# A change to a kernel

A Trainium2 kernel in Tile. Each change is traced through the code before it is run; then its result is given, and at the end why.

## The inputs

From the reference program:

~~~python
D_MODEL = 1024
BATCH = 1
SEQ = 1024
DEPTH = 2
GRID_W = 64
CTX_LEN = 256
N_MIXERS = 2
RET_HEADS = 4
RET_QK_DIM = D_MODEL // RET_HEADS
RET_V_DIM = 2 * D_MODEL // RET_HEADS
RET_CHUNK = 128
DECAY_EXP_FWD = 5.0
DECAY_EXP_BWD = 5.5
ROPE_BASE = 10000.0
CONV_WIDTH = 3
FFN_HIDDEN = -(-8 * D_MODEL // (3 * 256)) * 256
N_RET_LAYERS = (DEPTH + N_MIXERS - 1) // N_MIXERS
N_CONV_LAYERS = DEPTH // N_MIXERS
EPS = 1e-6
kernel_name = "hybrid_retention_shortconv_dit"
_drawn_inputs = setup_inputs
def setup_inputs(seed: int = 0) -> dict:
    key = jax.random.key(seed)
    ks = jax.random.split(key, 20)
    D, F = D_MODEL, FFN_HIDDEN
    nrm = jax.random.normal
    f32 = jnp.float32
    return {
        "x": nrm(ks[0], (BATCH, SEQ, D), f32),
        "c": nrm(ks[1], (BATCH, D), f32),
        "ctx": nrm(ks[2], (BATCH, CTX_LEN, D), f32),
        "c_ctx": nrm(ks[3], (D,), f32),
        "ada_w": nrm(ks[4], (DEPTH, D, 6 * D), f32) * (0.5 * D ** -0.5),
        "ada_b": nrm(ks[5], (DEPTH, 6 * D), f32) * 0.02,
        "norm_mix": 1.0 + 0.02 * nrm(ks[6], (DEPTH, D), f32),
        "norm_ffn": 1.0 + 0.02 * nrm(ks[7], (DEPTH, D), f32),
        "ret_w_qkvg": nrm(ks[8], (N_RET_LAYERS, D, 6 * D), f32) * D ** -0.5,
        "ret_w_o": nrm(ks[9], (N_RET_LAYERS, 2 * D, D), f32) * (2 * D) ** -0.5,
        "conv_w_in": nrm(ks[10], (N_CONV_LAYERS, D, 3 * D), f32) * D ** -0.5,
        "conv_w": nrm(ks[11], (N_CONV_LAYERS, CONV_WIDTH, D), f32) * CONV_WIDTH ** -0.5,
        "conv_w_out": nrm(ks[12], (N_CONV_LAYERS, D, D), f32) * D ** -0.5,
        "ffn_w1": nrm(ks[13], (DEPTH, D, F), f32) * D ** -0.5,
        "ffn_w3": nrm(ks[14], (DEPTH, D, F), f32) * D ** -0.5,
        "ffn_w2": nrm(ks[15], (DEPTH, F, D), f32) * F ** -0.5,
        "final_norm": 1.0 + 0.02 * nrm(ks[16], (D,), f32),
    }
def setup_inputs(seed=0):
    import zlib
    import numpy as np
    out = dict(_drawn_inputs(seed))
    spreads = {}
    factors = {'norm_mix': 3.885, 'norm_ffn': 6.457, 'final_norm': 2.85}
    for name, (base, spread) in spreads.items():
        noise = np.random.default_rng([zlib.crc32(name.encode()), seed]).standard_normal(out[name].shape)
        drawn = base * np.exp(spread * noise) if base else spread * noise
        out[name] = __import__('jax').numpy.asarray(drawn.astype(out[name].dtype))
    for name, factor in factors.items():
        out[name] = (out[name] * factor).astype(out[name].dtype)
    return out
~~~

## The kernel

This version passes the check below. Parts that the changes do not touch are left out, as marked.

~~~python
from collections import deque
from contextlib import ExitStack
import numpy as np
import concourse.bass as bass
import concourse.tile as tile
from concourse import mybir
from concourse._compat import with_exitstack
from concourse.masks import make_identity
F32 = mybir.dt.float32
F32R = mybir.dt.float32r
I32 = mybir.dt.int32
AF = mybir.ActivationFunctionType
ALU = mybir.AluOpType
P = 128
D = 1024
T = 1024
CTX = 256
TB = 512
NTB = T // TB
KT = D // P
HEADS = 4
DK = 256
DV = 512
NCH = T // P
NCX = CTX // P
FH = 2816
FT = FH // P
EPS = 1e-6
OT = HEADS * DV // P
ADA = ((0, 2), (0, 4), (0, 3), (0, 5), (1, 1), (1, 0), (1, 2), (1, 4), (1, 3), (1, 5))
C_ADAB = 0
C_NMIX = 96
C_NFFN = 112
C_FIN = 128
C_CONV = 136
N_COLS = 160
N_UNITS = 38
N_EXTRA = 6
N_TILES = 12
W_AHEAD = 8
G_AHEAD = 3
ADA_EARLY = 42
ADA_AT = 36
@with_exitstack
def hybrid_kernel(ctx: ExitStack, tc: tile.TileContext, a: dict):
    nc = tc.nc
    const = ctx.enter_context(tc.tile_pool(name="const", bufs=1))
    up = ctx.enter_context(tc.tile_pool(name="up", bufs=N_UNITS))
    tp = ctx.enter_context(tc.tile_pool(name="tp", bufs=N_TILES))
    sm = ctx.enter_context(tc.tile_pool(name="sm", bufs=4))
    dr = ctx.enter_context(tc.tile_pool(name="dr", bufs=1, space=bass.MemoryType.DRAM))
    pp = ctx.enter_context(
        tc.tile_pool(name="pp", bufs=8, space=bass.MemoryType.PSUM, reuse_waits="tile")
    )
    def unit():
        return up.tile([P, 2, 512], F32R, tag="u", name="u")
    def raw():
        return up.tile([P, 1024], F32, tag="u", name="raw")
    def ttile():
        return tp.tile([P, 512], F32, tag="t", name="tt")
    first_phase = ExitStack()
    extra = {"e": first_phase.enter_context(tc.tile_pool(name="ep", bufs=N_EXTRA))}
    def raw2():
        return extra["e"].tile([P, 1024], F32, tag="e", name="raw2")
    def next_phase():
        first_phase.close()
        extra["l"] = ctx.enter_context(tc.tile_pool(name="lp", bufs=2 * N_EXTRA))
    def ttile2():
        return extra["l"].tile([P, 512], F32, tag="l", name="t2")
    def bank():
        return pp.tile([P, 512], F32, tag="p", name="ps")
    cols = const.tile([P, N_COLS], F32, name="cols")
    nc.sync.dma_start(cols, a["cols"])
    cc = const.tile([P, KT, 2], F32, name="cc")
    nc.sync.dma_start(cc, a["cc"])
    sc = const.tile([P, KT, 2], F32, name="sc")
    nc.scalar.activation(sc, cc, AF.Silu)
    ident = const.tile([P, P], F32, name="ident")
    make_identity(nc, ident)
    ones = const.tile([P, P], F32, name="ones")
    nc.vector.memset(ones, 1.0)
    hooks = deque()
    def nothing():
        pass
    def unit_done(n=1):
        for _ in range(n):
            if hooks:
                work = hooks.popleft()
                work()
                if work is nothing:
                    return
    def flush():
        while hooks:
            hooks.popleft()()
    def split(dst_hi, dst_lo, src, negative=False):
        if negative:
            nc.scalar.activation(dst_hi, src, AF.Copy, scale=-1.0)
            nc.vector.scalar_tensor_tensor(
                dst_lo, src, -1.0, dst_hi.bitcast(F32), op0=ALU.mult, op1=ALU.subtract
            )
        else:
            nc.scalar.copy(dst_hi, src)
            nc.vector.tensor_sub(dst_lo, src, dst_hi.bitcast(F32))
    def mm3(ps, w_hi, w_lo, x_hi, x_lo, first, last, group=True):
        kw = {} if group else {"skip_group_check": True}
        nc.tensor.matmul(ps, w_hi, x_lo, start=first, stop=False, **kw)
        nc.tensor.matmul(ps, w_lo, x_hi, start=False, stop=False, **kw)
        nc.tensor.matmul(ps, w_hi, x_hi, start=False, stop=last, **kw)
    def rsqrt(dst, v, n):
        s = sm.tile([P, 8], I32, tag="rs_i", name="rs_i")
        nc.vector.tensor_scalar(
            s[:, :n], v.bitcast(I32), 1, None, op0=ALU.logical_shift_right
        )
        nc.vector.tensor_scalar(
            dst.bitcast(I32), s[:, :n], -1, 1597463007, op0=ALU.mult, op1=ALU.add
        )
        for _ in range(3):
            u = sm.tile([P, 8], F32, tag="rs_u", name="rs_u")
            nc.vector.tensor_tensor(u[:, :n], dst, dst, op=ALU.mult)
            nc.vector.scalar_tensor_tensor(
                u[:, :n], u[:, :n], -0.5, v, op0=ALU.mult, op1=ALU.mult
            )
            nc.vector.scalar_tensor_tensor(
                dst, u[:, :n], 1.5, dst, op0=ALU.add, op1=ALU.mult
            )
    def to_scale(s, gain):
        nc.vector.scalar_tensor_tensor(s, s, 1.0, gain, op0=ALU.add, op1=ALU.mult)
    def ada_raw(b):
        out = []
        for half in range(2):
            r = raw()
            nc.sync.dma_start(r, a["ada_w"][b, :, half * 1024 : (half + 1) * 1024])
            out += [r[:, k * 256 : (k + 1) * 256] for k in range(4)]
        return out
    mods = {k: const.tile([P, KT], F32, name=f"ada_{k[0]}_{k[1]}") for k in ADA}
    gains = {(0, 4): C_NFFN, (1, 1): C_NMIX + 8, (1, 4): C_NFFN + 8}
    c_row = const.tile([P, D], F32, name="c_row")
    ada_w, ada_sums = {}, {}
    def ada_load(t):
        if t < ADA_EARLY:
            r = raw()
            ada_w[t] = [r[:, :512], r[:, 512:]]
            nc.sync.dma_start(r, a["ada_t"][t])
        elif t < len(ADA) * KT:
            ada_w[t] = [ttile2(), ttile2()]
            for e in range(2):
                nc.sync.dma_start(ada_w[t][e], a["ada_t"][t][:, e * 512 : (e + 1) * 512])
    def ada_start():
        nc.sync.dma_start(c_row, a["c_row"].to_broadcast([P, D]))
        nc.scalar.activation(c_row, c_row, AF.Silu)
        ada_load(0)
        ada_load(1)
    def ada_next():
        if not ada_w:
            return
        t = min(ada_w)
        if not ADA_EARLY - 2 <= t < ADA_EARLY:
            ada_load(t + 2)
        w = ada_w.pop(t)
        (i, n), ct = ADA[t // KT], t % KT
        if ct == 0:
            ada_sums[i, n] = sm.tile([P, 2, KT], F32, tag="ada", name="ada")
        sums = ada_sums[i, n]
        for e in range(2):
            k = slice(e * 512, (e + 1) * 512)
            nc.vector.scalar_tensor_tensor(
                w[e], w[e], 1.0, c_row[:, k], op0=ALU.mult, op1=ALU.mult,
                accum_out=sums[:, e, ct : ct + 1],
            )
        if ct == KT - 1:
            out = mods[i, n]
            o = C_ADAB + i * 48 + n * 8
            nc.vector.tensor_add(out, sums[:, 0], sums[:, 1])
            nc.vector.tensor_add(out, out, cols[:, o : o + KT])
            if (i, n) in gains:
                to_scale(out, cols[:, gains[i, n] : gains[i, n] + KT])
    def until(ready):
        while not ready():
            hooks.popleft()()
    def urgent(work):
        hooks.extendleft(reversed(work))
    def ada_both(i, chunk, mid=nothing):
# ... lines 183 to 201 left out
        out = const.tile([P, KT, 2], F32, name=f"adab_{i}_{chunk}")
        o = C_ADAB + i * 48 + chunk * 8
        nc.vector.tensor_tensor(
            out, cps[:, : 2 * KT].rearrange("p (k v) -> p k v", v=2),
            cols[:, o : o + 8].unsqueeze(2).to_broadcast([P, KT, 2]), op=ALU.add,
        )
        return out
    def sq_add(acc, h, first, n=512, eng=nc.vector):
        if first:
            nc.scalar.activation(acc[:, :n], h, AF.Square)
        else:
            s = ttile()
            nc.scalar.activation(s[:, :n], h, AF.Square)
            eng.tensor_tensor(acc[:, :n], acc[:, :n], s[:, :n], op=ALU.add)
    def rstd(acc, nb, ps):
        for j in range(nb):
# ... lines 218 to 221 left out
        v = sm.tile([P, 8], F32, tag="rs_v", name="rs_v")
        nc.vector.tensor_scalar(
            v[:, :nb], ps[:, :nb], 1.0 / D, EPS, op0=ALU.mult, op1=ALU.add
        )
        y = sm.tile([P, 8], F32, tag="rs_y", name="rs_y")
        rsqrt(y[:, :nb], v[:, :nb], nb)
        return y
    def rstd_diag(acc, n):
        nb = n // P
        y = rstd(acc, nb, bank())
        dg = ttile()
        for j in range(nb):
            nc.vector.tensor_scalar(
                dg[:, j * P : (j + 1) * P], ident, y[:, j : j + 1], None, op0=ALU.mult
            )
        return dg
    def spread(dg, n):
        rb = bank()
        nc.tensor.matmul(rb[:, :n], ones, dg[:, :n], start=True, stop=True)
        return rb
    def grouped(steps, n):
        def run(i):
            for step in steps[i : i + n]:
                step()
        return [lambda i=i: run(i) for i in range(0, len(steps), n)]
    def in_parts(src):
        u = unit()
        split(u[:, 0], u[:, 1], src)
        return u
    S_X = {1: (0, 0), 2: (1, 0), 3: (1, 1)}
    S_ALL = range(1, 8)
    S_AHEAD = 4
    def x_parts(xc, n, kt, t):
        u = unit()
        split(u[:, 0], u[:, 1], t)
        xc[n][kt] = u
    def x_sums(xc, b, kt):
        x11, x12, x21, x22 = (b[kt + 4 * i, j] for i in range(2) for j in range(2))
        def step(n, dst, p, q):
            nc.vector.tensor_sub(dst, p, q)
            x_parts(xc, n, kt, dst)
        def seven():
            nc.vector.tensor_sub(x21, x21, x12)
            step(7, x12, x12, x11)
        return {
            5: lambda: step(5, x12, x12, x11),
            6: lambda: step(6, x12, x22, x12),
            7: seven,
            4: lambda: x_parts(xc, 4, kt, x21),
        }
    S_BATCH = (1, 2, 5, 6, 7, 3, 4)
    def winograd(xc, blocks, alloc=raw, order=(0, 1), also=nothing, batch=0):
        seq = [(p, n) for n in S_BATCH for p in range(batch)]
        steady = len(seq)
        seq += [(batch, 2), (batch, 1)]
        for p in range(batch, len(blocks)):
            seq += [(p, 5), (p, 6), (p + 1, 2), (p, 7), (p + 1, 1), (p, 4), (p, 3)]
        seq = [(p, n) for p, n in seq if p < len(blocks)]
        raws, ws = {}, {}
        def load(p, j):
            if p < len(blocks):
                r = alloc()
                src = blocks[p][0]
                nc.sync.dma_start(r, src[:, j * 1024 : (j + 1) * 1024])
                if p < batch and j:
                    nc.gpsimd.dma_start(r[:, :512], src[:, 1536:], accum_op=ALU.add)
                raws[p] = [*raws.get(p, ()), r[:, :512], r[:, 512:]]
        def loads_with(i):
            p, n = seq[i]
            if i < steady:
                if n == 2:
                    load(p, 1)
                if n == 4 and p < 2:
                    load(batch, p)
                return
            if n == (1 if alloc is raw else 5):
                load(p + 1, 0)
            if n == 5:
                load(p + 1, 1)
        def weight(i):
            if i < len(seq):
                p, n = seq[i]
                loads_with(i)
                wa, wb, wc, wd = (raws[p] + [None, None])[:4]
                src = {1: wa, 2: wb, 3: wb, 4: wd, 5: wc, 6: wc, 7: wa}[n]
                if n == 5 and i >= steady:
                    nc.vector.tensor_add(wc, wc, wd)
                elif n == 6:
                    nc.vector.tensor_sub(wc, wc, wa)
                elif n == 7:
                    nc.vector.tensor_sub(wa, wd, wc)
                elif n == 3:
                    nc.vector.tensor_sub(wb, wb, wc)
                    raws[p][:2] = None, None
                if n == (4 if i < steady else 3):
                    del raws[p]
                u = unit()
                split(u[:, 0], u[:, 1], src, batch and n in (2, 4, 5))
                ws[i] = u
        def loads():
            load(0, 0)
            if not batch:
                load(0, 1)
            for p in range(1, batch):
                load(p, 0)
        ahead = [loads] + [lambda i=i: weight(i) for i in range(S_AHEAD)]
        return ahead, lambda *tail: winograd_products(
            xc, blocks, tail, seq, ws, weight, order, also, steady
        )
    def winograd_products(xc, blocks, tail, seq, ws, weight, order, also, steady):
        banks, m = {}, {}
        for i, (p, n) in enumerate(seq):
            consume = blocks[p][1]
            if i == len(seq) - tail[0]:
                tail[1]()
            until(lambda: i in ws and len(xc[n]) == 4)
            weight(i + S_AHEAD)
            first = n in (1, 2, 5)
            where = p, {2: "b", 5: "c", 3: "c"}.get(n, "a")
            if first:
                banks[where] = bank()
            ps, w = banks[where], ws.pop(i)
            for kt in range(4):
                c = slice(kt * P, (kt + 1) * P)
                x = xc[n][kt]
                mm3(
                    ps, w[:, 0, c], w[:, 1, c], x[:, 0], x[:, 1],
                    first and kt == 0, kt == 3, False,
                )
            two, one = (2, 1) if i >= steady else (1, 2)
            if n in (two, 6, 7):
                m[p, n] = ttile()
                nc.scalar.copy(m[p, n], ps)
            if n == one:
                t = m.pop((p, two))
                nc.vector.tensor_add(t, t, ps)
                consume(0, order[0], t, True)
            if n == 7:
                t = m.pop((p, 7))
                nc.vector.tensor_add(t, t, banks[p, "c"])
                consume(1, order[1], t, True)
# ... lines 363 to 368 left out
            also()
            unit_done(2 if i < steady and n in (1, 2) else 1)
    def spilled(name, *counts, shape=(P, 512)):
        if not counts:
            return dr.tile(list(shape), F32, name=name)
        return [spilled(f"{name}_{i}", *counts[1:], shape=shape) for i in range(counts[0])]
    def parts_d(name, *counts):
        return spilled(name, *counts, shape=(P, 2, 512))
    def store_parts(dst, src, own):
        hi, lo = ttile().bitcast(F32R), (src if own else ttile()).bitcast(F32R)
        nc.scalar.copy(hi, src)
        nc.vector.tensor_sub(lo, src, hi.bitcast(F32))
        nc.gpsimd.dma_start(dst[:, 0], hi.bitcast(F32))
        nc.gpsimd.dma_start(dst[:, 1], lo.bitcast(F32))
# ... lines 383 to 392 left out
    def piece(src):
        out = []
        for e in range(2):
            r = raw2()
            nc.sync.dma_start(r, src[:, e * 1024 : (e + 1) * 1024])
            out += [r[:, :512], r[:, 512:]]
        return out
# ... lines 400 to 409 left out
    ctx_blocks = [a["w_kc"][0, j] for j in range(2)]
    ctx_blocks += [a["w_v"][h // 2, h % 2] for h in range(HEADS)]
    c_raws, c_ws = {}, {}
    def ctx_load(n):
        if n < 2 * len(ctx_blocks):
            c_raws[n] = piece(ctx_blocks[n // 2][n % 2])
    def ctx_weight(b, kt):
        if b < len(ctx_blocks):
            c_ws[b, kt] = in_parts(c_raws[2 * b + kt // 4][kt % 4])
    def middle():
        rb = spread(box["dg"], CTX)
        for kt, h in enumerate(ch):
            nc.vector.scalar_tensor_tensor(
                h, h, s1[:, kt, 1:2], rb[:, :CTX], op0=ALU.mult, op1=ALU.mult
            )
        ctx_load(0)
        ctx_load(1)
        for kt in range(4):
            ctx_weight(0, kt)
    sh1 = ada_both(0, 0, middle)
    ac = {}
    for kt, h in enumerate(ch):
# ... lines 432 to 436 left out
        nc.vector.scalar_tensor_tensor(
            ac[kt][:, 1], h, sh, ac[kt][:, 0].bitcast(F32), op0=ALU.add, op1=ALU.subtract
        )
    xr = [raw() for _ in range(KT)]
    xt = {(kt, tb): xr[kt][:, tb * TB : (tb + 1) * TB] for kt in range(KT) for tb in range(NTB)}
    xc = {n: {} for n in S_ALL}
    def load_x(tb):
        for kt in range(KT):
            nc.sync.dma_start(xt[kt, tb], a["xT"][kt, tb])
    def x_hooks(tb):
        box = {}
        def sq(k2):
            if k2 == 0:
                box["acc"] = ttile()
            for kt in (2 * k2, 2 * k2 + 1):
                sq_add(box["acc"], xt[kt, tb], kt == 0, TB, nc.gpsimd)
        def diag():
            box["dg"] = rstd_diag(box["acc"], TB)
        def mod(k2):
            if k2 == 0:
                box["rb"] = spread(box["dg"], TB)
            for kt in (2 * k2, 2 * k2 + 1):
                h = xt[kt, tb]
                nc.vector.scalar_tensor_tensor(
                    h, h, s1[:, kt, 0:1], box["rb"], op0=ALU.mult, op1=ALU.mult
                )
                nc.scalar.activation(h, h, AF.Identity, bias=sh1[:, kt, 0:1])
        return (
            [lambda k2=k2: sq(k2) for k2 in range(4)],
            [nothing, diag, nothing, nothing] + [lambda k2=k2: mod(k2) for k2 in range(4)],
        )
    x_made = {}
    def x_operand(n, kt):
        if n in S_X:
            i, j = S_X[n]
            x_parts(xc, n, kt, xt[kt + 4 * i, j])
            return
        if kt not in x_made:
            x_made[kt] = x_sums(xc, xt, kt)
        x_made[kt][n]()
    def operand_hooks(n):
        return [lambda kt=kt: x_operand(n, kt) for kt in range(4)]
    kdec = const.tile([P, HEADS, NCH + NCX, 2], F32, name="kdec")
    nc.scalar.dma_start(kdec, a["kdec"])
    odec = const.tile([P, HEADS, 2], F32, name="odec")
# ... lines 482 to 488 left out
    ss = [sm.tile([P, NCH], F32, name=f"ss{h}", bufs=1) for h in range(HEADS)]
    ys = [sm.tile([P, NCH], F32, name=f"ys{h}", bufs=1) for h in range(HEADS)]
    def chunk(n, d):
        return NCH + n if n < NCX else (n - NCX if d == 0 else NCH + NCX - 1 - n)
    def get(key, src):
        if key not in loaded:
            t = ttile2() if key[0] in roomy else ttile()
            nc.sync.dma_start(t, src)
            loaded[key] = t
    def load_update(h, n, d, keys=True):
        c = chunk(n, d)
        if keys:
            get(("k", h, c // 2, d), k_d[h][c // 2])
        if h < 2 or c >= NCH:
            get(("v", h, c), v_d[h][c])
    def load_read(h, n, d):
        if d == 0:
            load_update(h, n, d, False)
    def value(h, c):
        if (h, c) not in vs:
            v = loaded["v", h, c]
            t = unit()
            nc.scalar.copy(t[:, 0], v)
            nc.gpsimd.tensor_sub(t[:, 1], v, t[:, 0].bitcast(F32))
            vs[h, c] = t
    def prepare_update(h, n, d):
        c = chunk(n, d)
        k = loaded["k", h, c // 2, d][:, (c % 2) * DK : (c % 2 + 1) * DK]
        kd = kdec[:, h, c, d : d + 1]
        pool, tag = (up, "u") if h == 0 and n <= NCX else (tp, "t")
        t = pool.tile([P, 2, DK], F32R, tag=tag, name="kh")
        nc.scalar.activation(t[:, 0], k, AF.Copy, scale=kd)
        nc.vector.scalar_tensor_tensor(
            t[:, 1], k, kd, t[:, 0].bitcast(F32), op0=ALU.mult, op1=ALU.subtract
        )
        kh[h, n, d] = t
        value(h, c)
    def prepare_read(h, n, d):
        if d == 0:
            value(h, chunk(n, d))
    def load_parts(src):
        t = unit()
        nc.sync.dma_start(t.bitcast(F32), src)
        return t
    def load_value(h, n, d):
        c = chunk(n, d)
        if h >= 2 and c < NCH and (h, c) not in vs:
            vs[h, c] = load_parts(vp_d[h - 2][c])
    def load_queries(h, n, d):
        c = chunk(n, d)
        if (h, c // 4) not in qh:
            qh[h, c // 4] = [load_parts(q_d[h][m][c // 4]) for m in range(2)]
        if d == 0:
            load_value(h, n, d)
            if (h, c // 4) not in sh:
                sh[h, c // 4] = load_parts(s_d[h][c // 4])
    def update(h, n, d):
# ... lines 546 to 565 left out
    def read(h, n, d):
# ... lines 567 to 570 left out
        for m in range(2):
            mm3(
                ops, q[m][:, 0, t0], q[m][:, 1, t0],
                s_hl[d][m][:, 0], s_hl[d][m][:, 1], m == 0, m == 1 and d == 1,
            )
        if d == 0:
            v, s = vs[h, c], sh[h, c // 4]
            mm3(ops, s[:, 0, t0], s[:, 1, t0], v[:, 0], v[:, 1], False, True)
        od = odec[:, h, d : d + 1]
        if (h, c) not in part:
            ob = ttile2()
            nc.scalar.activation(ob, ops, AF.Copy, scale=od)
            part[h, c] = ob
            return
        o = part[h, c]
        nc.vector.scalar_tensor_tensor(o, ops, od, o, op0=ALU.mult, op1=ALU.add)
        sq = ttile()
        nc.scalar.activation(sq, o, AF.Square, accum_out=ss[h][:, c : c + 1])
    def rms(h):
        vv = sm.tile([P, 8], F32, tag="rs_v", name="rs_v")
        nc.vector.tensor_scalar(vv, ss[h], 1.0 / DV, EPS, op0=ALU.mult, op1=ALU.add)
        rsqrt(ys[h], vv, NCH)
    def gate(h, c):
        if c < NCH:
            gt = ttile()
            nc.sync.dma_start(gt, g_d[h][c])
            gates[h, c] = gt
# ... lines 598 to 611 left out
    def o_finish():
        while o_late:
            o_late.pop()()
    def o_place(h, c):
# ... lines 616 to 623 left out
        def part(*k):
            return o_parts[p, *k, c4 // 2]
        def store(dst, src):
            if c4 % 2:
                nc.gpsimd.dma_start(dst[:, c4 - 1 : c4 + 1].rearrange("p c x -> p (c x)"), src)
        def late():
            if j == 0:
                store(og_d[h][0], part(i, 0))
            elif i == 0:
                t1 = part(0, 0)
                nc.vector.tensor_sub(t1[:, e], og, t1[:, e])
# ... lines 635 to 653 left out
    def ahead(i, on_read, on_update, d):
        if i < len(seq):
            if seq[i][0] is not None:
                on_read(*seq[i][0], d)
            for u in seq[i][1]:
                on_update(*u, d)
    roomy = ["v", "k"]
    def start():
        for i in range(3):
            for d in range(2):
                ahead(i, load_read, load_update, d)
        for d in range(2):
            ahead(0, prepare_read, prepare_update, d)
        roomy.remove("k")
    def ctx_out(b, t, ps):
        out = ttile()
        nc.scalar.copy(out, ps)
        if b >= 2:
            nc.scalar.dma_start(v_d[b - 2][NCH + t], out)
            return
        for e in range(2):
            nc.scalar.dma_start(
                k_d[2 * b + e][NCH // 2][:, t * DK : (t + 1) * DK], out[:, e * DK : (e + 1) * DK]
            )
    def ctx_layer(tail):
        load_x(0)
        ctx_load(2)
        load_x(1)
        for kt in range(4, KT):
            ctx_weight(0, kt)
        for b in range(len(ctx_blocks)):
            ps = [bank() for _ in range(NCX)]
            if b == len(ctx_blocks) - 1:
                urgent(tail)
            for kt in range(KT):
                if kt % 4 == 0:
                    ctx_load(2 * b + 3 + kt // 4)
                ctx_weight(b + 1, kt)
                w = c_ws.pop((b, kt))
                for t in range(NCX):
                    x = ac[kt][:, :, t * P : (t + 1) * P]
                    mm3(ps[t], x[:, 0], x[:, 1], w[:, 0], w[:, 1], kt == 0, kt == KT - 1)
                if kt % 2 == 1:
                    unit_done(2 if b > 1 and kt % 4 == 1 else 1)
            for t in range(NCX):
                ctx_out(b, t, ps[t])
    T_ORDER = (2, 1, 5, 6, 7, 4, 3)
    T_PIECE = {2: ("12",), 1: ("11",), 5: ("21", "22")}
    def by_tokens(blocks):
        seq = [(p, n) for p in range(len(blocks)) for n in T_ORDER]
        raws, ws = {}, {}
        def load_piece(p, name):
            raws[p, name] = piece(blocks[p][0][int(name[0]) - 1, int(name[1]) - 1])
        def load(i):
            if i < len(seq):
                p, n = seq[i]
                for name in T_PIECE.get(n, ()):
                    load_piece(p, name)
            if 2 <= i < len(seq) + 2 and seq[i - 2][1] == 6:
                load_piece(seq[i - 2][0], "12")
        def weight(i, kt):
            if i < len(seq):
                p, n = seq[i]
                wa, wb, wc, wd = (
                    raws[p, k][kt] if (p, k) in raws else None for k in ("11", "12", "21", "22")
                )
                src = {1: wa, 2: wb, 3: wb, 4: wd, 5: wc, 6: wc}.get(n)
                if n == 5:
                    nc.vector.tensor_add(wc, wc, wd)
                elif n == 6:
                    nc.vector.tensor_sub(wc, wc, wa)
                elif n == 7:
                    src = ttile()
                    nc.vector.tensor_sub(src, wd, wc)
                elif n == 3:
                    nc.vector.tensor_sub(wb, wb, wc)
                ws[i, kt] = in_parts(src)
        def loads():
            load(0)
            load(1)
        ahead = [loads] + [lambda kt=kt: weight(0, kt) for kt in range(4)]
        return ahead, lambda at={}: by_tokens_products(blocks, seq, ws, load, weight, at)
    def by_tokens_products(blocks, seq, ws, load, weight, at):
        banks, m = {}, {}
        for i, (p, n) in enumerate(seq):
            if i in at:
                at[i]()
            load(i + 2)
            until(lambda: len(xc[n]) == 4 and len(ws) >= 4)
            consume = blocks[p][1]
            w = [ws.pop((i, kt)) for kt in range(4)]
            for t in range(4):
# ... lines 746 to 751 left out
                for kt in range(4):
                    x = xc[n][kt][:, :, t * P : (t + 1) * P]
                    mm3(
                        ps, x[:, 0], x[:, 1], w[kt][:, 0], w[kt][:, 1],
                        first and kt == 0, kt == 3, False,
                    )
                if n in (2, 6, 7):
# ... lines 759 to 773 left out
    def turned(h, c0, k2):
        ps = bank()
        for e in range(2):
            for m in range(2):
                o = e * DK + m * P
                nc.tensor.transpose(ps[:, o : o + P], k2[m][:, e * P : (e + 1) * P], ident)
        t = ttile()
        nc.scalar.copy(t, ps)
        nc.scalar.dma_start(k_d[h][c0 // 2], t)
# ... lines 783 to 797 left out
    rope = {}
    def load_rope():
        rope["t"] = [raw(), raw()]
        for e in range(2):
            nc.scalar.dma_start(rope["t"][e], a["rope"][:, e])
        mask_t = ttile()
        nc.scalar.dma_start(mask_t, a["mask"])
        rope["mask"] = mask_t.rearrange("p (h i) -> p h i", h=HEADS)
    def rotary(alloc, done):
        early = {}
        def consume(j, tb, ps, own):
            if tb not in early:
                early[tb] = ps
                return
# ... lines 812 to 814 left out
            r, c = alloc(), ttile()
            out = [r[:, :TB], r[:, TB:]]
            nc.gpsimd.tensor_tensor(out[0], x, first, op=ALU.mult)
            nc.gpsimd.tensor_tensor(x, x, other, op=ALU.mult)
            nc.vector.tensor_tensor(c, ps, sin if j else cos, op=ALU.mult)
            nc.vector.tensor_tensor(out[1], ps, cos if j else sin, op=ALU.mult)
            def sums():
                if j:
                    nc.vector.tensor_sub(out[0], out[0], c)
                else:
                    nc.vector.tensor_sub(out[0], c, out[0])
                nc.vector.tensor_add(out[1], out[1], x)
                done(tb, out)
            urgent([nothing, sums])
        return consume
    def head_blocks(h):
        qs = {}
        def queries(tb, out):
            qs[tb] = out
            for m in range(2):
                store_parts(q_d[h][m][tb], out[m], False)
        def keys(tb, ks):
            def both():
                for e in range(2):
                    turned(h, tb * 4 + e * 2, [k[:, e * 2 * P : (e + 1) * 2 * P] for k in ks])
            hooks.extend([lambda: scores(h, tb, qs[tb], ks), both])
        return [
            (a["w_q"][h], rotary(raw2, queries)),
            (a["w_k"][h], rotary(raw, keys)),
        ]
    def valued(p):
        def consume(j, c, ps, own):
            if p:
                store_parts(vp_d[j][c], ps, own)
                return
            t = ps
            if not own:
                t = ttile()
                nc.scalar.copy(t, ps)
            nc.scalar.dma_start(v_d[j][c], t)
        return consume
    def gated(p):
        def consume(j, c, ps, own):
            t = ps if own else ttile()
            nc.scalar.activation(t, ps, AF.Silu)
            nc.scalar.dma_start(g_d[2 * p + j][c], t)
        return consume
    (sq0, mod0), (sq1, mod1) = x_hooks(0), x_hooks(1)
    hooks.extend(sq0 + mod0)
    for f, g in zip(sq1, operand_hooks(2)):
        hooks.extend([f, g])
    hooks.extend(operand_hooks(1) + mod1)
    for n in T_ORDER[2:]:
        hooks.extend(operand_hooks(n))
    v_ahead, v_products = by_tokens(
        [(a["w_v"][p], valued(p), ada_next if p else nothing) for p in range(2)]
    )
    qk_ahead, qk_products = winograd(
        xc, [x for h in range(HEADS) for x in head_blocks(h)], raw2
    )
    g_ahead, g_products = by_tokens([(a["w_g"][p], gated(p), ada_next) for p in range(2)])
    last = 2 * len(T_ORDER) - 1
    def close():
        next_phase()
        start()
    ctx_layer(v_ahead)
    hooks.append(ada_start)
    v_products({last - 1: load_rope, last: lambda: urgent(qk_ahead)})
    mask = rope["mask"]
    qk_products(S_AHEAD + 1, lambda: urgent(g_ahead))
    rope.clear()
    g_products({last: close})
    H = {}
    D_OUT = {1: (0, 0), 5: (1, 1), 6: (0, 1), 3: (0, 1), 7: (1, 1), 2: (0, 0), 4: (1, 0)}
    D_AHEAD = 3
    TOKENS = slice(0, TB)
    LATER = slice(0, TB // 2), slice(TB // 2, TB)
    D_LOADS = 3
    D_FIRST = (1, 5, 6)
    def down(src, nh, w, gate, residual, order, consume, then=(), last=False):
        seq = [(n, i) for n in (1, 5, 6, 3, 7, 4, 2) for i in range(nh)]
        wr, ws, xl, xs, accs = {}, {}, {}, {}, {}
        def w_load(k, half):
            if k not in wr:
                wr[k] = raw()
            c = slice(half * 512, (half + 1) * 512)
            nc.sync.dma_start(wr[k][:, c], w[k][:, c])
        def w_add(i):
            nc.gpsimd.dma_start(wr[i][:, 512:], w[nh + i][:, 512:], accum_op=ALU.add)
        loaded = [0]
        def x_loads(end, must=False):
            while loaded[0] < min(end, len(seq)):
                m = loaded[0]
                if src(*seq[m]) is None:
                    if not must:
                        return
                    until(lambda: src(*seq[m]) is not None)
                xl[m] = ttile()
                dst, x = xl[m], src(*seq[m])
                if len(x.shape) == 3:
                    dst = dst.rearrange("p (c t) -> p c t", c=4)
                nc.sync.dma_start(dst, x)
                loaded[0] += 1
        def operands(m):
            x_loads(m + 1, True)
            x_loads(m + 1 + D_LOADS)
            if m >= len(seq):
                return
            n, i = seq[m]
            xs[m] = in_parts(xl.pop(m))
            wa, wc = wr[i][:, :512], wr[i][:, 512:]
            if n != 1:
                wb, wd = wr[nh + i][:, :512], wr[nh + i][:, 512:]
            if n == 6:
                nc.vector.tensor_sub(wc, wc, wa)
            if n in (3, 7):
                t = ttile()
                nc.vector.tensor_sub(t, wb if n == 3 else wd, wc)
            else:
                t = wa if n == 1 else {5: wc, 6: wc, 2: wb, 4: wd}[n]
            ws[m] = in_parts(t)
        def load_h():
            for kt in range(4, KT):
                H[kt, order[0]] = ttile2()
                nc.sync.dma_start(H[kt, order[0]], residual(kt, order[0]))
        def update(n, kt, tb, ps, t):
            g = gate[:, kt : kt + 1]
            if n in D_FIRST:
                h = H[kt, tb] = ttile() if n == 1 else ttile2()
                nc.scalar.activation(h, ps, AF.Copy, scale=g)
                nc.gpsimd.dma_start(h, residual(kt, tb), accum_op=ALU.add)
            else:
                h, ps = H[kt, tb][:, t], ps[:, t]
                nc.vector.scalar_tensor_tensor(h, ps, g, h, op0=ALU.mult, op1=ALU.add)
        def norm_steps(tb):
            box = {}
            def diag():
                box["dg"] = rstd_diag(accs[tb], TB)
            def bank_of(i, step):
                if i == 0:
                    box["rb"] = spread(box["dg"], TB)
                step(box["rb"])
            return [diag, nothing] + [lambda i=i, f=f: bank_of(i, f) for i, f in enumerate(consume(tb))]
        def complete(kt, tb, t):
            h = H[kt, tb]
            if tb not in accs:
                accs[tb] = ttile()
                nc.scalar.activation(accs[tb], h, AF.Square)
            else:
                sq_add(accs[tb][:, t], h[:, t], False, t.stop - t.start)
            if not last:
                nc.scalar.dma_start(h_d[kt][tb], h)
        ahead = [lambda i=i: w_load(i, 0) for i in range(nh)]
        ahead[3:3] = [lambda: x_loads(D_LOADS)]
        ahead += [lambda m=m: operands(m) for m in range(D_AHEAD)]
        def step(ps, c, w, x, t, first, end):
            k = slice(c * P, (c + 1) * P)
            mm3(ps[:, t], w[:, 0, k], w[:, 1, k], x[:, 0, t], x[:, 1, t], first, end, False)
        def run():
            banks, kept = {}, []
            def finished(n, c, ps, t):
                j, r = D_OUT[n]
                kt, tb = 4 * j + c, order[r]
                update(n, kt, tb, ps, t)
                if n in (3, 7, 2, 4):
                    complete(kt, tb, t)
                if last and n in (2, 4):
                    result_tile(kt, t)
            for m, (n, i) in enumerate(seq):
                which = "A" if n in (1, 6, 7, 4) else "B"
                if i == 0:
                    if n == 7:
                        load_h()
                    if n == 5:
                        until(lambda: src(2, nh - 1) is not None)
                    if n in (1, 5, 2):
                        banks[which] = [bank() for _ in range(4)]
                    if n == 4:
                        hooks.extend(then[:1])
                        hooks.extend(norm_steps(order[1]))
                        hooks.extend(then[1:])
                    if n == 2 and last:
                        hooks.extend(
                            lambda kt=kt: result_turn(kt, LATER[0]) for kt in range(4, KT)
# ... lines 999 to 1008 left out
                t = TOKENS
                if last and n == 2:
                    kept.append((w, x))
                    t = LATER[0]
                for c in range(4):
                    step(banks[which][c], c, w, x, t, n in (1, 5, 2) and i == 0, i == nh - 1)
                if i == nh - 1:
                    for c in range(4):
                        finished(n, c, banks[which][c], t)
                unit_done(2 if n in (1, 2, 4) or nh == 4 else 1)
            if last:
                flush()
                acc = accs[order[0]]
# ... lines 1022 to 1043 left out
    def h_of(kt, tb):
        return h_d[kt][tb]
    def x_steps(n_pairs):
        parts, have = {}, set()
        def put(n, pr, t):
            (nc.scalar if n < 4 else nc.gpsimd).dma_start(x_d[n - 1][pr], t)
            have.add((n, pr))
        def take(pr, i, j, t):
            parts[pr, i, j] = t
            if (i, j) != (0, 1):
                put({(0, 0): 1, (1, 0): 2, (1, 1): 3}[i, j], pr, t)
            if all((pr, i, j) in parts for i in range(2) for j in range(2)):
                x11, x12, x21, x22 = (parts.pop((pr, i, j)) for i in range(2) for j in range(2))
                t2, t4 = [], []
                def one():
                    nc.vector.tensor_sub(x12, x12, x11)
                    put(5, pr, x12)
                    t2.append(ttile2())
                    nc.vector.tensor_sub(t2[0], x22, x12)
                    put(6, pr, t2[0])
                def two():
                    nc.vector.tensor_sub(x11, t2[0], x11)
                    put(7, pr, x11)
                    t4.append(ttile2())
                    nc.vector.tensor_sub(t4[0], x21, t2[0])
                    put(4, pr, t4[0])
                hooks.extend([nothing] * (4 if pr == 0 else 0) + [one, two])
        return take, lambda n, pr: x_d[n - 1][pr] if (n, pr) in have else None
    def modulator(up, s, sh):
        xc, _, _, order = up
        box = {}
        def one(kt, tb, rb):
            i, j = kt // 4, order.index(tb)
            h, k = H[kt, tb], slice(kt, kt + 1)
            nc.vector.scalar_tensor_tensor(h, h, s[:, k], rb, op0=ALU.mult, op1=ALU.mult)
            if i == j:
                nc.scalar.activation(h, h, AF.Identity, bias=sh[:, k])
            else:
                nc.scalar.activation(h, h, AF.Identity, bias=box["sh"][:, k], scale=-1.0)
            if (i, j) != (0, 1):
                x_parts(xc, {(0, 0): 1, (1, 0): 2, (1, 1): 3}[i, j], kt % 4, h)
        def steps(tb):
            if not box:
                box["sh"] = sm.tile([P, KT], F32, tag="nsh", name="nsh", bufs=2)
                nc.vector.tensor_scalar(box["sh"], sh, -1.0, None, op0=ALU.mult)
            return [lambda rb, kt=kt: one(kt, tb, rb) for kt in range(KT)]
        return steps
    def up_layer(blocks, batch, order, also=nothing):
        xc = {n: {} for n in S_ALL}
        ahead, products = winograd(xc, blocks, raw, order, also, batch)
        def run(tail):
            x11, x12, x21, x22 = (
                [H[kt + 4 * i, order[j]] for kt in range(4)] for i in range(2) for j in range(2)
            )
            def add(dst, src):
                for d, t in zip(dst, src):
                    nc.gpsimd.dma_start(d, t, accum_op=ALU.add)
            def operands(n, x):
                return [lambda kt=kt: x_parts(xc, n, kt, x[kt]) for kt in range(4)]
            norms = [hooks.popleft() for _ in range(len(hooks))]
            hooks.extend(norms[:-4])
            hooks.append(lambda: add(x11, x12))
            hooks.extend(norms[-4:])
            hooks.append(lambda: add(x12, x22))
            hooks.append(lambda: add(x22, x11))
            hooks.append(lambda: add(x21, x22))
            for n, x in ((5, x11), (6, x22), (7, x12), (4, x21)):
                hooks.extend(operands(n, x))
            products(7, lambda: hooks.extend(tail))
            flush()
        return xc, ahead, run, order
    def ffn(i, order):
        sv = {}
        take, src = x_steps(FT // 2)
        def pair(pr):
            def act(j, tb, ps, own):
                t = ps if own else ttile()
                nc.scalar.activation(t, ps, AF.Silu)
                sv[pr, j, tb] = t
            def mul(j, tb, ps, own):
                t = sv.pop((pr, j, tb))
                nc.vector.tensor_tensor(t, t, ps, op=ALU.mult)
                take(pr, j, order.index(tb), t)
            return [(a["w1"][i, pr], act), (a["w3"][i, pr], mul)]
        count = iter(range(10**6))
        def also():
            n = next(count)
            if i == 0 and n == ADA_AT:
                ada_load(ADA_EARLY)
                ada_load(ADA_EARLY + 1)
            elif n > ADA_AT and n % 3 == 0:
                ada_next()
        blocks = [x for pr in range(FT // 2) for x in pair(pr)]
        return up_layer(blocks, 4, order, also), src
    def ffn_down(i, up, src, consume, then=(), last=False):
        ahead, run = down(
            src, FT // 2, a["w2"][i], mods[i, 5], h_of, up[3], consume, then, last
        )
        up[2](grouped(ahead, 3))
        run()
    def result(tb):
        def one(kt, rb):
            t = ttile()
            nc.vector.scalar_tensor_tensor(
                t, H[kt, tb], cols[:, C_FIN + kt : C_FIN + kt + 1], rb,
                op0=ALU.mult, op1=ALU.mult,
            )
            nc.sync.dma_start(a["outT"][kt * P : (kt + 1) * P], t)
        return [lambda rb, kt=kt: one(kt, rb) for kt in range(KT)]
    r_banks = {}
    half = KT // 2
    def result_turn(kt, t):
        for tt in range(t.start // P, t.stop // P):
            k = tt, kt // half
            if k not in r_banks:
                r_banks[k] = bank()
            o = kt % half * P
            nc.tensor.transpose(
                r_banks[k][:, o : o + P], H[kt, 1][:, tt * P : (tt + 1) * P], ident
            )
    def result_tile(kt, t):
        h = H[kt, 1][:, t]
        nc.scalar.activation(h, h, AF.Copy, scale=cols[:, C_FIN + kt : C_FIN + kt + 1])
    def result_norm(acc, t):
        return rstd(acc[:, t], (t.stop - t.start) // P, bank())
    def result_end(y, t):
        t0 = t.start // P
        for e in (1, 0):
            for tt in range(t0, t.stop // P):
                r = ttile()
                ps, f = r_banks.pop((tt, e)), y[:, tt - t0 : tt - t0 + 1]
                if tt % 2:
                    nc.scalar.activation(r, ps, AF.Copy, scale=f)
                else:
                    nc.vector.tensor_scalar(r, ps, f, None, op0=ALU.mult)
                nc.sync.dma_start(a["out"][tt * P : (tt + 1) * P, e * 512 : (e + 1) * 512], r)
    def conv_tap(k, ft):
        o = C_CONV + k * 8 + ft
        return cols[:, o : o + 1]
    cx = {}
    def conv_blocks(pr):
        def gates_c(j, tb, ps, own):
            t = ps
            if not own:
                t = ttile()
                nc.scalar.copy(t, ps)
            cx[pr, j, tb] = t
        def gated_x(j, tb, ps, own):
            t = cx[pr, j, tb]
            nc.vector.tensor_tensor(t, t, ps, op=ALU.mult)
            gated.add((j, tb))
        held, gated = {}, set()
        def conv(j, tb, ps, own):
            held[j, tb] = ps
            for k in [k for k in held if {(k[0], 0), (k[0], 1)} <= gated]:
                conv_one(*k, held.pop(k))
        def conv_one(j, tb, ps):
# ... lines 1201 to 1207 left out
            else:
                pieces.append((0, y[:, :1], other[:, TB - 1 :]))
            for k, dst, src in pieces:
                nc.vector.scalar_tensor_tensor(
                    dst, src, conv_tap(k, ft), dst, op0=ALU.mult, op1=ALU.add
                )
            nc.vector.tensor_tensor(y, y, ps, op=ALU.mult)
            take(pr, j, tb, y)
        return [
            (a["w_ci"][1, pr], gates_c), (a["w_ci"][2, pr], gated_x), (a["w_ci"][0, pr], conv),
        ]
    take, c_src = x_steps(KT // 2)
    ffn0, src0 = ffn(0, (1, 0))
    conv_up = up_layer([x for pr in range(4) for x in conv_blocks(pr)], 4, (0, 1))
    ffn1, src1 = ffn(1, (1, 0))
    o_ready = set()
    def o_src(n, i):
        p, b = i // 4, i % 4
        k, tb = S_X.get(n, (0 if n == 5 else 1, 0))
        if 2 * p + k not in o_ready:
            return None
        src = og_d[2 * p + k][tb] if n in S_X else os_d[{5: 0, 6: 1, 7: 2, 4: 3}[n]][p]
        return src[:, :, b * P : (b + 1) * P]
    o_ahead, o_run = down(
        o_src, OT // 2, a["w_o"], mods[0, 2], lambda kt, tb: a["xT"][kt, tb], (0, 1),
        modulator(ffn0, mods[0, 4], mods[0, 3]), ffn0[1],
    )
    for i, (r, _) in enumerate(seq):
        for d in range(2):
            ahead(i, read, update, d)
            ahead(i + 1, prepare_read, prepare_update, d)
            ahead(i + 2, load_queries, load_value, d)
            ahead(i + 3, load_read, load_update, d)
            unit_done(2 if i > 2 * NCH else 1)
            if i == len(seq) - W_AHEAD and d == 0:
                hooks.extend(grouped(o_ahead, 4))
        if r is not None and r[1] == steps - 1:
            h = r[0]
            rms(h)
            for c in range(G_AHEAD):
                gate(h, c)
            hooks.append(nothing)
            hooks.extend(lambda h=h, c=c: finish(h, c) for c in range(NCH))
            hooks.extend([o_finish, lambda h=h: o_ready.add(h)])
    o_run()
    ffn_down(0, ffn0, src0, modulator(conv_up, mods[1, 1], mods[1, 0]), conv_up[1])
    c_ahead, c_run = down(
        c_src, KT // 2, a["w_co"], mods[1, 2], h_of, (0, 1),
        modulator(ffn1, mods[1, 4], mods[1, 3]), ffn1[1],
    )
    conv_up[2](grouped(c_ahead, 3))
    c_run()
    ffn_down(1, ffn1, src1, result, (), True)
    flush()
def _constants():
    tok = np.arange(T)
    n = DK // 4
    freqs = (10000.0 ** (-np.arange(n) / n)).astype(np.float32)
    ang = np.concatenate(
        [pos.astype(np.float32)[None] * freqs[:, None] for pos in (tok // 64, tok % 64)]
    ).astype(np.float64)
    rope = np.stack([np.cos(ang), np.sin(ang)], axis=1)
    h = np.arange(HEADS)
    lf = np.log1p(-np.exp2(-5.0 - h)).astype(np.float32).astype(np.float64)
    lb = np.log1p(-np.exp2(-5.5 - h)).astype(np.float32).astype(np.float64)
    scale = DK**-0.5
    p = np.arange(P)
    kdec = np.zeros((P, HEADS, NCH + NCX, 2), np.float64)
    for c in range(NCH):
        i = (c * P + p)[:, None]
        kdec[:, :, c, 0] = np.exp(-(i + 1) * lf) * scale
        kdec[:, :, c, 1] = np.exp((i - T) * lb) * scale
    for c in range(NCX):
        i = (c * P + p)[:, None]
        kdec[:, :, NCH + c, 0] = np.exp((CTX - 1 - i) * lf) * scale
        kdec[:, :, NCH + c, 1] = np.exp(i * lb) * scale
    odec = np.stack([np.exp((p[:, None] + 1) * lf), np.exp((P - p[:, None]) * lb)], axis=2)
    j, i = p[:, None, None], p[None, None, :]
    both = np.where(j < i, 1.0, np.where(j == i, 2.0, np.exp((j - i) * (lf + lb)[None, :, None])))
    mask = both * np.exp(-(j + 1) * lf[None, :, None]) * scale
    return {
        "rope": rope.astype(np.float32),
        "kdec": kdec.astype(np.float32),
        "odec": odec.astype(np.float32),
        "mask": mask.astype(np.float32).reshape(P, -1),
    }
def _blocks(w, nk):
    return w.reshape(nk, P, -1, 2, P).transpose(2, 1, 3, 0, 4).reshape(-1, P, nk * 256)
def _col(v):
    return v.reshape(-1, KT, P).transpose(2, 0, 1).reshape(P, -1)
def _layout(i):
    w = i["ret_w_qkvg"][0]
    perm = np.arange(DK).reshape(2, 2, DK // 4).transpose(1, 0, 2).reshape(-1)
    wq = [w[:, h * DK : (h + 1) * DK][:, perm] for h in range(HEADS)]
    wk = [w[:, D + h * DK : D + (h + 1) * DK][:, perm] for h in range(HEADS)]
    def pieces(x):
        x = x.reshape(2, 4, P, -1, 2, 512).transpose(3, 4, 0, 2, 1, 5)
        return x.reshape(-1, 2, 2, P, 2048)
    def rows(w):
        return w.reshape(-1, P, w.shape[-1])
    def paired(w):
        x = w.reshape(D, 2, -1, P).transpose(0, 2, 1, 3).reshape(D, -1)
        return _blocks(x, KT)
    heads = i["ret_w_o"][0].reshape(HEADS, DV, D)
    arrays = {
        "xT": i["x"][0].reshape(NTB, TB, KT, P).transpose(2, 0, 3, 1),
        "cxT": i["ctx"][0].reshape(CTX, KT // 2, 2, P).transpose(1, 3, 2, 0)
        .reshape(KT // 2, P, 2 * CTX),
        "cc": np.stack([_col(i["c"][0]), _col(i["c_ctx"])], axis=2),
# ... lines 1317 to 1327 left out
        "w_kc": pieces(np.concatenate(wk, axis=1)),
        "w_v": pieces(w[:, 2 * D : 4 * D]),
        "w_g": pieces(w[:, 4 * D :]),
        "w_o": rows(heads[[0, 2, 1, 3]]),
# ... lines 1332 to 1339 left out
def kernel(**inputs):
# ... lines 1341 to 1345 left out
    for name, v in given.items():
        arrays[f"in_{name}"] = v
        aps[name] = nc.dram_tensor(
            f"in_{name}", v.shape, mybir.dt.from_np(v.dtype), kind="ExternalInput"
        ).ap()
    aps["outT"] = nc.dram_tensor("out_T", (D, TB), F32, kind="ExternalOutput").ap()
    aps["out"] = nc.dram_tensor("out", (T - TB, D), F32, kind="ExternalOutput").ap()
# ... lines 1353 to 1358 left out
~~~

## The check

Each version is built for the chip and then run in the instruction-level simulator with its race detector on. The run must end, and the outputs must be finite and agree with the reference within bounds. A version can fail by a data race, a semaphore race, a deadlock, NaN or inf, wrong values, a read of memory that it has not written, or a refusal by the build. The simulator fills memory that was never written with NaN and refuses most reads of bytes that still belong to an earlier tile. Tile gives a tile its slot at its first write; tiles of one tag take their slots in the order in which the code first writes them, while other ready work may be reordered; a deadlock over slots is found when the kernel is built.

## Change 1, to the kernel above

~~~diff
--- before.py
+++ after.py
@@ -69,6 +69,18 @@
         return extra["l"].tile([P, 512], F32, tag="l", name="t2")
     def bank():
         return pp.tile([P, 512], F32, tag="p", name="ps")
+    begin = len(nc.cur_bb.bb.instructions)
+    def in_written_order():
+        behind = mybir.DependencyInfo(mybir.DependencyClass.NoSync, mybir.DependencyReason.DATA)
+        last = {}
+        for ins in nc.cur_bb.bb.instructions[begin:]:
+            if ins.engine not in (mybir.EngineType.DVE, mybir.EngineType.Activation):
+                continue
+            if "DMA" in type(ins).__name__:
+                continue
+            if ins.engine in last:
+                tc.add_manual_dep(ins, last[ins.engine], behind, reason="in_written_order")
+            last[ins.engine] = ins.name
     cols = const.tile([P, N_COLS], F32, name="cols")
     nc.sync.dma_start(cols, a["cols"])
     cc = const.tile([P, KT, 2], F32, name="cc")
@@ -1259,6 +1271,7 @@
     c_run()
     ffn_down(1, ffn1, src1, result, (), True)
     flush()
+    in_written_order()
 def _constants():
     tok = np.arange(T)
     n = DK // 4
~~~

### Trace

1. The diff, in order. Hunk one adds `begin = len(nc.cur_bb.bb.instructions)` after `bank()`, and the function `in_written_order`. That function walks the recorded instructions, keeps those on DVE and Activation whose class name lacks "DMA", and calls `tc.add_manual_dep(ins, last[ins.engine], behind, ...)`. Hunk two calls it once, after the final `flush()`. No tile, shape, bank, semaphore or index is altered; only the scheduler's freedom is.

2. Are the names and arguments in place? `mybir`, `tc` and `nc` are in scope. `behind` is a `DependencyInfo` of class NoSync and reason DATA. The second argument is a name string, since `last[ins.engine] = ins.name`. `begin` is taken before the first `cols` load, so the walk starts there. The printed code opens no `tc.If` or `For_i` that would change `cur_bb`. No operand is added, so no engine or memory rule is involved.

3. Which way does an edge point? For the first three kept DVE instructions v0, v1, v2: v0 finds no entry and is stored; v1 is recorded with target v0; v2 with target v1. A NoSync edge that queues work behind an instruction runs from the later one to the earlier one, which is what `ins` to `last` gives. The same holds for a middle pair and for the final pair at `ffn_down(1, ...)`. All edges point back in trace order, as do data dependencies, so these two kinds close no cycle.

4. Could an edge remove a wait and open a race? A NoSync edge only adds an ordering request. Data dependencies found by access tracking remain and still draw their semaphores. The Trainium skill's VectorE page warns that a same-engine read after write needs a real wait. For instance, `rsqrt` writes `u` and reads it on the next VectorE line. That pair has its own tracked dependency, and the new edge is recorded beside it. Nothing printed replaces the one by the other.

5. Can the forced order deadlock over slots? A blocked DVE or Activation first write now also blocks every later chained instruction on that engine, including one that would free the slot. Formerly such a later one could be moved forward. A first test is whether the live tiles, counted in written order, ever exceed the pool.

6. Tag "u", 38 slots, in `v_products`. `T_ORDER` is 2,1,5,6,7,4,3. Before operand 3 is made, six operands hold 6 x 4 = 24 units, four `xr` raws remain because `x22` is still needed, and two weight groups hold up to 8. That is 36. Late in the second block there are 28 operand units, 2 rope raws, up to 3 ada raws (`ada_load(t + 2)` precedes the pop of t), and 4 or more weights: 37 or more. The exact place of a further weight in the trace is in left-out lines.

7. Tag "u" in `qk_products`: 28 operands, weights i to i+4 (5 units, since `weight(i + S_AHEAD)` precedes the matmuls of i), 2 rope raws and up to 2 key raws from `rotary(raw, keys)`: 37, before any ada raws still held. Weight i-1 was read by matmuls already written, and TensorE is not chained by the change. The units used by `scores` are partly left out and are not counted.

8. Tag "l", 12 slots, in attention. Each head keeps 8 `part` tiles. At trip i, `prepare` covers i+1 and `load` covers i+3, so value loads for i+2 and i+3 remain: 2 trips x 2 directions = 4. The sum is 8 + 4 = 12, exactly the pool. This case matters because `value` on Activation would otherwise sit in front of the `finish` work that frees `part`. The count fits in written order. For h >= 2 the non-context values come from `load_parts` into "u", so pressure on "l" is less.

9. Tag "l" in the down projections. H takes 4 "t" tiles at n = 1, then 4 + 4 "l" at n = 5 and 6, and 4 "l" in `load_h`: 12. The next "l" users are `t2` in `x_steps` and the late ada loads. In `S_BATCH` order, pair 0 is complete only after products 3 and 4, whose `until(len(xc[n]) == 4)` has already traced every operand that reads H. The late ada loads begin at trip 36, after the 28 steady trips. The H slots therefore have their last reads earlier in the trace.

10. PSUM, 8 banks. In `down`, A serves 1, 6, 7, 4 and B serves 5, 3, then 2. At n = 4, B's last reads in `update(3, ...)` are already traced, so 4 banks are free for `rstd` and `spread`. At n = 2, A's reads by `update(4, ...)` precede the four new `bank()` calls. Outside the last down projection, at most 4 new banks plus the norm bank are live at n = 2, below 8. An evacuation on either engine never sits behind the first write it must enable.

11. Tag "t", 12 slots, in attention: for heads past the first, about 4 key loads, up to 4 `kh` tiles, 3 gates and a square tile come to 12. `update`, `finish` and `late` are partly left out, so the exact peak cannot be formed. Is it certain to exceed 12? No printed line shows that: at each trip `read` and `update` for i are traced before `prepare` for i+1, so the `kh` tiles of i can go first.

12. Does leaving DMAs out of the chain matter? Loads and accumulating stores stay free apart from the written order of first writes per tag. For example, `update` writes `h` on Activation, then a GpSimd DMA adds the residual, then a later DVE or Activation instruction reads `h`. All three point forward in the trace, so this DMA only delays the chain. If an Activation-queue DMA's class name does not contain "DMA", it is chained too, again backward in the trace.

13. Weighing. Values cannot change, since the same instructions run with the same data dependencies. The sole way to fail is a slot cycle found at build, in "t" or "u" where counts are tight or partly unseen. The printed counts come near the pools in written order, which suggests that the pools suit that order. The riskiest place is the `value` copy ahead of `finish` on tag "l"; it is closed by `ahead(i + 3, load_read, load_update, d)` leaving only four loads beside eight parts. The forecast is a pass, with deadlock as the alternative.

Verdict before the run: it passes the check (chance of passing: 69 in 100).

### Result

The version deadlocked.

~~~text
DeadlockException: Deadlock detected!
Tile t2_5913 (needed by I-5914, InstActivation from kernel.py::594) is waiting for a slot of tag 'l' of pool 'lp' (bufs=12); all of that tag's slots are held by t2_5370, t2_5399, t2_5431, t2_5460, t2_5492, t2_5521, t2_5551, t2_5577, t2_5761, t2_5795, t2_5836, t2_5878.
If the tiles on a line above must be live at the same time, raise bufs= for their tag or give some of them another tag.
  line 1366, in kernel: with tile.TileContext(nc) as tc:
~~~

## Trying a fix

The message names a Copy activation on line 594, which in the changed file is the write of `ob` in `read`, waiting on tag 'l' with all 12 slots held. The spacing of the names fits eight `part` tiles of head 0 (t2_5370 to t2_5577) and four value loads of head 1 (t2_5761 to t2_5878). Step 8 stopped at 8 + 4 and left out the ninth tile, head 1's first `ob`. The `value` copies and `finish` hooks that free slots are written after it. Formerly they could pass it; the edges to `last[ins.engine]` now put them behind it. The repair must make the written order fit. Loads two trips ahead leave two values there, not four. SBUF has little room for more slots, and this keeps every edge.

~~~diff
--- before.py
+++ after.py
@@ -1250,5 +1250,5 @@
             ahead(i + 1, prepare_read, prepare_update, d)
             ahead(i + 2, load_queries, load_value, d)
-            ahead(i + 3, load_read, load_update, d)
+            ahead(i + 2, load_read, load_update, d)
             unit_done(2 if i > 2 * NCH else 1)
             if i == len(seq) - W_AHEAD and d == 0:
~~~

At head 1's first read, 8 + 2 + 1 = 11 tiles of tag 'l' are live. Each later step adds one `part`, exchanges one value and finishes one old `part`, so the peak is 12. Loads still precede `prepare_update` by a trip. This rests on the left-out `finish` freeing its tile at once. Fewer key tiles also ease tag 't', but its peak, and left-out uses of 'u', could still show a second deadlock. Chance of passing: 50 in 100.

The patched version passed the check.

The run confirms that values loaded two trips ahead let the build finish with each added edge kept; the patched version was not run on a chip. The patch cures the fault and gives up one trip of load lead, for keys as well as values. It does not confirm the labelling of the holders, the peak of 12 or the prompt release by `finish`, which rest on id spacing and left-out lines. `start` still loads three trips. Line 594 belongs to the numbering of the changed file: the diff adds 12 lines above, so the write of `ob` is line 582 in the numbering printed for the kernel.

## Why change 1 failed

The rule that decides the case comes from the check's text: a tile takes its slot at its first write, and tiles of one tag are first written in the order of the code. On a pinned engine, a first write may therefore wait only for releases that do not need later work of that engine.

Two orders in the printed code matter here. `read` is written before the trip's `prepare_update`, whose `value` copies are Activation work. The `finish` calls enter `hooks` only after a head's last trip, behind `nothing`. Any Activation work in `finish` would stand behind the waiting write directly; its lines are left out. DVE work there would stand behind the DVE half of `prepare_update`, which reads an Activation result.

Before the change the scheduler could move a `value` copy or a `finish` forward, and that freedom was what protected these lines.

On a chip. The build stops while the instructions are being ordered, so no program exists and nothing reaches a chip.

The trace in hindsight. Step 8 went wrong. It found "8 + 4 = 12, exactly the pool" and concluded "The count fits in written order". It counted the tiles standing before the next head's first read and left out the tile that this read writes: 8 + 4 + 1 = 13.

It did not check whether a `finish` is written before that read. The printed loop shows `ahead(i, read, update, d)` ahead of `unit_done`, and the first hook reached among those of the finished head is `nothing`, which ends that `unit_done`.

Step 13 repeated the error: the four loads beside eight parts were the setting of the fault, not what closed it. Its sentence that a failure could come only from a slot cycle "in "t" or "u"" was false as well, since the message names tag 'l'. Its inference that the pools suit written order fails for "l", which needed work moved forward; in the patched version the shorter load lead makes room instead.

Step 5 had set a right first test; where the count passes the pool, it is decided by whether the releases need later work of the pinned engine.

To carry over. When an edit pins an engine to written order, recount each tight tag at the first writes on that engine with the new tile included. Where the count passes the pool, confirm that some release can happen without work written later on the pinned engine. A pool that is exactly full just before such a write fails if all its releases need such later work.
